# A change to a kernel

A Trainium2 kernel in Tile for eight cores. Each change is traced through the code before it is run; then its result is given, and at the end why.

## The inputs

From the reference program:

~~~python
D_MODEL = 2048
BATCH = 1
SEQ = 256
DEPTH = 1
RET_HEADS = 4
RET_HEAD_DIM = 256
RET_WIDTH = RET_HEADS * RET_HEAD_DIM
RET_CHUNK = 128
RET_ROPE_THETA = 10000.0
MOBA_HEADS = 8
MOBA_HEAD_DIM = 128
MOBA_WIDTH = MOBA_HEADS * MOBA_HEAD_DIM
MOBA_BLOCK = 256
MOBA_TOPK = 3
MOBA_Q_CHUNK = 64
ROPE_THETA = 500000.0
ROT_DIM = MOBA_HEAD_DIM // 4
D_FF = 5632
CONV_WIDTH = 3
EPS = 1e-6
IN_SIZES = (RET_WIDTH, RET_WIDTH, RET_WIDTH, RET_WIDTH,
            MOBA_WIDTH, MOBA_WIDTH, MOBA_WIDTH,
            D_MODEL, D_MODEL)
IN_TOTAL = sum(IN_SIZES)
kernel_name = "hybrid_retention_moba_convffn"
_drawn_inputs = setup_float32
def setup_float32(seed: int = 0) -> dict:
    key = jax.random.key(0)
    ks = jax.random.split(key, 14)
    f32 = jnp.float32
    def normal(k, shape, scale):
        return jax.random.normal(k, shape, f32) * scale
    def gain(k, shape):
        return 1.0 + 0.05 * jax.random.normal(k, shape, f32)
    return {
        "x": jax.random.normal(ks[0], (BATCH, SEQ, D_MODEL), f32),
        "attn_norm_w": gain(ks[1], (DEPTH, D_MODEL)),
        "w_in": normal(ks[2], (DEPTH, D_MODEL, IN_TOTAL), D_MODEL ** -0.5),
        "ret_norm_w": gain(ks[3], (DEPTH, RET_WIDTH)),
        "w_ret_up": normal(ks[4], (DEPTH, RET_WIDTH, D_MODEL), RET_WIDTH ** -0.5),
        "w_moba_up": normal(ks[5], (DEPTH, MOBA_WIDTH, D_MODEL), MOBA_WIDTH ** -0.5),
        "w_out": normal(ks[6], (DEPTH, D_MODEL, D_MODEL), D_MODEL ** -0.5),
        "ffn_norm_w": gain(ks[7], (DEPTH, D_MODEL)),
        "w_ffn_up": normal(ks[8], (DEPTH, D_MODEL, 2 * D_FF), D_MODEL ** -0.5),
        "conv_w": normal(ks[9], (DEPTH, CONV_WIDTH, 2 * D_FF), CONV_WIDTH ** -0.5),
        "conv_b": normal(ks[10], (DEPTH, 2 * D_FF), 0.01),
        "w_ffn_down": normal(ks[11], (DEPTH, D_FF, D_MODEL), D_FF ** -0.5),
        "final_norm_w": gain(ks[12], (D_MODEL,)),
    }
def setup_float32(seed=0):
    import zlib
    import numpy as np
    out = dict(_drawn_inputs(seed))
    spreads = {}
    factors = {'ret_norm_w': 3.491, 'conv_b': 8.0}
    for name, (base, spread) in spreads.items():
        noise = np.random.default_rng([zlib.crc32(name.encode()), seed]).standard_normal(out[name].shape)
        drawn = base * np.exp(spread * noise) if base else spread * noise
        out[name] = __import__('jax').numpy.asarray(drawn.astype(out[name].dtype))
    for name, factor in factors.items():
        out[name] = (out[name] * factor).astype(out[name].dtype)
    return out
def setup_inputs():
    return {k: jnp.asarray(v).astype(jnp.bfloat16) for k, v in setup_float32(0).items()}
~~~

## The kernel

This version passes the check below.

~~~python
import math
from contextlib import ExitStack
import ml_dtypes
import numpy as np
from concourse import bass, mybir
from concourse.libnrt import PhysicalAddress, logical_to_physical_core_id
from concourse.kernels.custom_comms.operand import DstId, remote_transfer
BF = mybir.dt.bfloat16
F32 = mybir.dt.float32
F16 = mybir.dt.float16
ACTF = mybir.ActivationFunctionType
ALU = mybir.AluOpType
AX = mybir.AxisListType
EPS = 1e-6
GROUPS = [list(range(8))]
CORES = ("core_a", "core_b", "hbm")
def input_shard_spec():
    return {
        "w_ret_up": (None, None, CORES),
        "w_moba_up": (None, None, CORES),
        "w_out": (None, None, CORES),
        "w_ffn_down": (None, CORES, None),
        "ret_norm_w": (None, CORES),
        "ffn_norm_w": (None, CORES),
        "final_norm_w": (CORES,),
    }
def _tables():
    f = (np.float32(10000.0) ** (-np.arange(0, 256, 2, dtype=np.float32) / np.float32(256))).astype(np.float64)
    hi = f[:, None] * 16.0 * np.arange(16)[None, :]
    lo = f[:, None] * np.arange(16)[None, :]
    rt = np.concatenate([0.25 * np.cos(hi), 0.25 * np.sin(hi), np.cos(lo), np.sin(lo)], 1).astype(np.float32)
    pos = np.arange(256, dtype=np.float32)
    f2 = np.float32(500000.0) ** (-np.arange(0, 32, 2, dtype=np.float32) / np.float32(32))
    ang2 = (pos[:, None] * f2[None, :]).T
    c2, s2 = np.cos(ang2).astype(np.float32), np.sin(ang2).astype(np.float32)
    rotm = np.concatenate([np.concatenate([c2, c2], 0), np.concatenate([-s2, s2], 0)], 1)
    lg = np.tile(np.log1p(-np.exp2(-5.0 - np.arange(4)))[None, :], (128, 1)).astype(np.float32)
    return np.concatenate([rt, lg], 1), rotm.astype(np.float32)
def _phys(arm):
    base = arm.logical - arm.logical % 8
    return [logical_to_physical_core_id(base + r, arm.node_id_4 & 1, trn_type="TRN2") for r in range(8)]
def kernel(tc, ins, outs):
    with ExitStack() as es:
        _body(es, tc, ins, outs[0])
def _body(es, tc, ins, out):
    nc = tc.nc
    FR = mybir.dt.float32r
    sb = es.enter_context(tc.sbuf_pool(name="sb", bufs=1))
    big = es.enter_context(tc.sbuf_pool(name="big", bufs=1))
    tmp = es.enter_context(tc.sbuf_pool(name="tmp", bufs=2))
    psp = es.enter_context(tc.psum_pool(name="psp", bufs=8))
    PE, V, S, G, SP = nc.tensor, nc.vector, nc.scalar, nc.gpsimd, nc.sync
    ET = mybir.EngineType
    def T(name, shape, dt=BF):
        return sb.tile(shape, dt, name=name)
    def bank(name, shape, dt=F32):
        return psp.tile(shape, dt, name=name, tag="b")
    def after(inst, target):
        tc.add_manual_dep(inst.ins, target.ins.name, mybir.DependencyInfo(mybir.DependencyClass.Sync, mybir.DependencyReason.DATA))
    rt, rotm = _tables()
    d_rt = nc.inline_tensor(rt, name="c_rt")
    d_rotm = nc.inline_tensor(rotm.astype(np.float16), name="c_rotm")
    x = ins["x"][0]
    w_in = ins["w_in"][0].rearrange("(k p) c -> p k c", p=128)
    w_up = ins["w_ffn_up"][0].rearrange("(k p) c -> p k c", p=128)
    Q1 = T("Q1", [128, 2, 256])
    K1 = T("K1", [128, 2, 256])
    VV = T("VV", [128, 2, 2, 128])
    RG = T("RG", [128, 2, 128])
    MQ = T("MQ", [128, 256])
    MK = T("MK", [128, 256])
    ag1r = T("ag1r", [128, 8, 256])
    ag1m = T("ag1m", [128, 8, 256])
    ag2 = [T(f"ag2_{t}", [128, 8, 2, 128]) for t in range(2)]
    ag3 = [T(f"ag3_{t}", [128, 8, 2, 128]) for t in range(2)]
    MV = T("MV", [128, 2, 128])
    agss = T("agss", [128, 8, 2], F32)
    ag5s = [T(f"ag5s_{t}", [128, 8, 4], F32) for t in range(2)]
    shared = [MV, Q1, K1, VV, RG, MQ, MK, ag1r, ag1m, *ag2, *ag3, agss, *ag5s]
    cc = es.enter_context(tc.collective(replica_groups=GROUPS, shared_outs=[t[:] for t in shared], sems=27))
    sems = list(cc.sems)
    es.enter_context(tc.manual_schedule(engines={ET.PE, ET.SP, ET.Activation, ET.DVE, ET.Pool}))
    wz = T("wz", [128, 128])
    V.memset(wz[:], 0.0)
    vt = T("vt", [128, 128])
    cvt = T("cvt", [128, 768])
    V.memset(vt[:], 0.0)
    V.memset(cvt[:], 0.0)
    def warm(n):
        wm = bank("wm", [128, 128])
        for i in range(n):
            PE.matmul(wm[:], wz[:], wz[:], start=True, stop=True)
    warm(23)
    idt = T("idt", [128, 2, 128])
    idb, trib = idt[:, 0, :], idt[:, 1, :]
    xs = big.tile([128, 2, 2048], BF, name="xs", tag="xs")
    def load_x(q, t, h):
        q.dma_start(out=xs[:, t, h * 1024:(h + 1) * 1024], in_=x[t * 128:(t + 1) * 128, h * 1024:(h + 1) * 1024])
    load_x(SP, 0, 0)
    V.memset(idt[:], 0.0)
    G.affine_select(out=idb, in_=idb, compare_op=ALU.not_equal, fill=1.0, base=0, pattern=[[-1, 128]], channel_multiplier=1)
    wact = T("wact", [128, 1], F32)
    S.activation(out=wact[:], in_=wz[:, 0:1], func=ACTF.Exp)
    pidv = V.partition_id()
    pidg = G.partition_id()
    G.affine_select(out=trib, in_=trib, compare_op=ALU.is_ge, fill=-1e30, base=0, pattern=[[-1, 128]], channel_multiplier=1)
    WIN = 3
    hist = []
    def load(out_, in_, hold=None, win=WIN):
        d = SP.dma_start(out=out_, in_=in_)
        if win and len(hist) >= win:
            after(d, hist[-win])
        if hold is not None:
            after(d, hold)
        hist.append(d)
        return d
    load_x(S, 1, 0)
    tab = big.tile([128, 2, 256], F32, name="tab", tag="f2b")
    rtt, dist = tab[:, 0, 0:68], tab[:, 1, :].bitcast(mybir.dt.int32)
    lgt = T("lgt", [128, 1], F32)
    S.dma_start(out=vt[0:16, :], in_=ins["attn_norm_w"][0].rearrange("(k c) -> k c", c=128))
    pid = SP.partition_id()
    par = pid % 2
    wbig = big.tile([128, 3, 16, 256], BF, name="wbig", tag="wbig")
    w1, w2, w3 = wbig[:, 0], wbig[:, 1], wbig[:, 2]
    off = pid * 128 + par * 896
    def load_w(w, o, js=range(4)):
        for j in js:
            ks = slice(4 * j, 4 * j + 4)
            load(w[:, ks, :], w_in[:, ks, bass.ds(o, 256)], win=None)
    load_w(w3, off + 4096, (0, 1))
    load_w(w1, off, (0,))
    load_x(SP, 0, 1)
    load_w(w1, off, (1,))
    load_x(SP, 1, 1)
    SP.dma_start(out=rtt, in_=d_rt[:, :])
    rotm_t = T("rotm", [32, 2, 256], F16)
    prm = wz
    SP.dma_start(out=rotm_t[:], in_=d_rotm[:, :].rearrange("p (a t) -> p a t", a=2))
    load_w(w3, off + 4096, (2, 3))
    load_w(w1, off, (2, 3))
    idf = T("idf", [128, 128], FR)
    V.tensor_copy(out=idf[:], in_=idb)
    for i in range(2):
        V.tensor_copy(out=prm[:, 16 * i:16 * i + 16], in_=idb[:, 16 - 16 * i:32 - 16 * i])
    load_w(w2, off + 2048)
    wmv = T("wmv", [128, 8, 256])
    xh = w3[:, 0:8, :]
    mvs = w3[:, 8:10, :].rearrange("p h (t c) -> p h t c", t=2)
    wgr = T("wgr", [128, 16, 256])
    wgm = T("wgm", [128, 16, 256])
    cw, cb = ins["conv_w"][0], ins["conv_b"]
    ca, cbo = pid * 704, pid * 704 + 5632
    xo = T("xo", [128, 2, 256])
    def stream(w, src, n, win=None):
        step = w.shape[1] // n
        for j in range(n):
            ks = slice(step * j, step * j + step)
            load(w[:, ks, :], src(ks), win=win[j] if win else WIN)
    wmu = T("wmu", [128, 8, 256])
    wru = T("wru", [128, 8, 256])
    for j in range(2):
        load(wmv[:, 4 * j:4 * j + 4, :], w_in[:, bass.ds(par * 8 + 4 * j, 4), bass.ds((pid - par) * 128 + 6144, 256)], win=4)
    stream(wgr, lambda ks: w_in[:, ks, bass.ds(pid * 256 + 7168, 256)], 4, (4, 4, 3, 3))
    stream(wgm, lambda ks: w_in[:, ks, bass.ds(pid * 256 + 9216, 256)], 4, (4, 3, 3, 3))
    stream(wmu, lambda ks: ins["w_moba_up"][0].rearrange("(k p) c -> p k c", p=128)[:, ks, :], 2)
    stream(wru, lambda ks: ins["w_ret_up"][0].rearrange("(k p) c -> p k c", p=128)[:, ks, :], 2)
    onf = T("onf", [128, 128], FR)
    V.memset(onf[:].bitcast(F32), 1.0)
    onb = T("onb", [128, 1])
    V.memset(onb[:], 1.0)
    mhalf = T("mhalf", [128, 2], F32)
    V.memset(mhalf[:], -0.5)
    def bcast(dst, src, pattern="R p f -> S p R f", rearrange=False):
        sem = sems.pop(0)
        kw = {"rearrange" if rearrange else "repeat": pattern}
        inc = cc.remote_dma_broadcast_einops(dst, src, remote_sem=sem, **kw)
        trig = cc.last_trigger
        cc.wait_inc(sem, inc, acquire=[dst])
        return trig
    def pair_send(plan, acquire):
        sem = sems.pop(0)
        for arm in tc.SwitchCoreId([mybir.EngineType.Pool], n=128):
            ph = _phys(arm)
            me = arm.logical % 8
            trs, e = [], 0
            for other, dst, src, n in plan(me % 2):
                pa = PhysicalAddress.from_phys(ph[me ^ 1] if other else ph[me])
                trs.append(remote_transfer(
                    dst_ids=[DstId(rid=arm.pa.rid, pnc=pa.pnc)], dma_engine_mask=((1 << n) - 1) << e,
                    remote_sem=sem.sem, src=src, dst=dst))
                e += n
            cc.remote_dma_fused(trs)
        cc.wait_inc(sem, 16, acquire=acquire)
    def rsqrt(dst, ssum, scale, n):
        v = tmp.tile([128, n], F32, name="rsq_v", tag="rsq_v")
        V.tensor_scalar(out=v[:], in0=ssum, scalar1=scale, scalar2=EPS, op0=ALU.mult, op1=ALU.add)
        G.tensor_tensor(out=dst, in0=v[:], in1=mhalf[:, 0:n], op=ALU.pow)
    def diags(col):
        dgs = []
        for t in range(2):
            dg = tmp.tile([128, 128], FR, name="dg", tag="dg")
            V.tensor_scalar(out=dg[:], in0=idf[:], scalar1=col[:, t:t + 1], scalar2=None, op0=ALU.mult)
            dgs.append(dg)
        return dgs
    def bcast_rows(dgs, name):
        ps = bank(name, [128, 256])
        for t in range(2):
            PE.matmul(ps[:, t * 128:(t + 1) * 128], onf[:], dgs[t][:], start=True, stop=True)
        return ps
    ropeh = T("ropeh", [128, 2, 256], F16)
    dect = T("dect", [128, 256], F16)
    hi = [rtt[:, 16 * i:16 * i + 16].unsqueeze(2).broadcast_to([128, 16, 16]) for i in range(2)]
    lo = [rtt[:, 16 * i:16 * i + 16].unsqueeze(1).broadcast_to([128, 16, 16]) for i in (2, 3)]
    rm = big.tile([128, 2, 16, 16], F32, name="rm", tag="rope")
    G.iota(dist, pattern=[[1, 256]], base=0, channel_multiplier=-1)
    G.dma_start(out=cvt[8:9, 0:128], in_=ins["ret_norm_w"][:, :])
    G.dma_start(out=cvt[9:11, 0:128], in_=ins["ffn_norm_w"][0].rearrange("(k c) -> k c", c=128))
    for i in range(4):
        row = (cw[i:i + 1] if i < 3 else cb)[0].rearrange("(h c) -> h c", h=2)
        G.dma_start(out=cvt[2 * i:2 * i + 2, 0:704], in_=row[:, bass.ds(pidg * 704, 704)])
    def rope_prod(i):
        G.tensor_tensor(out=rm[:, 0], in0=hi[i], in1=lo[0], op=ALU.mult)
        G.tensor_tensor(out=rm[:, 1], in0=hi[1 - i], in1=lo[1], op=ALU.mult)
    def rope_sum(i):
        G.tensor_tensor(out=ropeh[:, i, :], in0=rm[:, 0].rearrange("p a b -> p (a b)"), in1=rm[:, 1].rearrange("p a b -> p (a b)"),
                        op=(ALU.subtract, ALU.add)[i])
    rope_prod(0)
    rope_sum(0)
    pg = bank("pg", [128, 128])
    gn = T("gn", [128, 16], F32)
    xT = big.tile([128, 16, 256], BF, name="xT", tag="xT")
    ss = T("ss", [128, 2, 2], F32)
    q3p = bank("q3p", [128, 2, 256])
    trs = []
    def transposes(h, t):
        if t == 0:
            trs.extend(bank("tr", [128, 4, 256], BF) for _ in range(2))
        for kk in range(8):
            k = 8 * h + kk
            PE.transpose(trs[2 * h + kk // 4][:, kk % 4, t * 128:(t + 1) * 128], xs[:, t, k * 128:(k + 1) * 128], idb)
    def evac(j, n):
        for kk in range(4):
            k = 4 * j + kk
            if kk >= n:
                S.activation(out=xT[:, k, :], in_=trs[j][:, kk, :], func=ACTF.Copy, scale=gn[:, k:k + 1])
            else:
                V.tensor_scalar(out=xT[:, k, :], in0=trs[j][:, kk, :], scalar1=gn[:, k:k + 1], scalar2=None, op0=ALU.mult)
    def squares(h, t):
        junk = tmp.tile([128, 1024], BF, name="junk", tag="junk", bufs=1)
        S.activation(out=junk[:], in_=xs[:, t, h * 1024:(h + 1) * 1024], func=ACTF.Square, accum_out=ss[:, t, h:h + 1])
    def proj_T(ps, w, ks):
        for k in ks:
            for c in range(2):
                mm = PE.matmul(ps[:, c, :], w[:, k, c * 128:(c + 1) * 128], xT[:, k, :], start=(k == 0 and c == 0), stop=(k == 15 and c == 1))
        return mm
    def proj_N(ps, w, j):
        for kk in range(4):
            k = 4 * j + kk
            for t in range(2):
                PE.matmul(ps[:, t, :], xT[:, k, t * 128:(t + 1) * 128], w[:, k, :], start=(k == 0 and t == 0), stop=(k == 15 and t == 1))
    q1p = bank("q1p", [128, 2, 256])
    transposes(0, 0)
    PE.matmul(pg[:, 0:16], vt[:], idt[:, 0, 0:16], start=True, stop=True)
    V.tensor_copy(out=gn[:], in_=pg[:, 0:16])
    transposes(0, 1)
    for t in range(2):
        squares(0, t)
    evac(0, 4)
    evac(1, 0)
    proj_T(q3p, w3, (0, 1, 2, 4, 3, 5, 6, 7))
    proj_T(q1p, w1, range(4))
    transposes(1, 0)
    proj_T(q1p, w1, (4, 5, 6))
    transposes(1, 1)
    for t in range(2):
        squares(1, t)
    V.tensor_copy(out=lgt[:], in_=rtt[:, bass.ds(pidv // 2 + 64, 1)])
    S.activation(out=dect[:], in_=dist, func=ACTF.Exp, scale=lgt[:])
    evac(2, 4)
    sst = T("sst", [128, 2], F32)
    V.tensor_reduce(out=sst[:], in_=ss[:], axis=AX.X, op=ALU.add)
    rstd = T("rstd", [128, 2], F32)
    rsqrt(rstd[:], sst[:], 1.0 / 2048, 2)
    rope_prod(1)
    rope_sum(1)
    G.affine_select(out=dect[:], in_=dect[:], compare_op=ALU.is_ge, fill=0.0, base=0, pattern=[[1, 256]], channel_multiplier=-1)
    evac(3, 4)
    dgs = diags(rstd)
    proj_T(q1p, w1, (7,))
    proj_T(q3p, w3, range(8, 16))
    qs = T("qs", [128, 2, 256])
    S.activation(out=qs[:], in_=q3p[:], func=ACTF.Copy)
    proj_T(q1p, w1, range(8, 12))
    rsp = bcast_rows(dgs, "rsp")
    rsb = T("rsb", [128, 256], F32)
    S.activation(out=rsb[:], in_=rsp[:], func=ACTF.Copy)
    psw = bank("psw", [128, 2, 256])
    PE.matmul(psw[:], prm[:], qs[:], start=True, stop=True)
    t3 = [big.tile([32, 2, 256], F32, name=f"t3{a}", tag=f"f2{a}") for a in "ab"]
    for c in range(2):
        V.tensor_tensor(out=t3[0][:, c, :], in0=q3p[0:32, c, :], in1=rotm_t[:, 0, :], op=ALU.mult)
    for c in range(2):
        V.tensor_tensor(out=t3[1][:, c, :], in0=psw[0:32, c, :], in1=rotm_t[:, 1, :], op=ALU.mult)
        G.tensor_tensor(out=t3[0][:, c, :], in0=t3[0][:, c, :], in1=t3[1][:, c, :], op=ALU.add)
    qk3 = T("qk3", [128, 2, 256])
    for c in range(2):
        V.tensor_tensor(out=qk3[:, c, :], in0=q3p[:, c, :], in1=rsb[:], op=ALU.mult)
    rp = big.tile([128, 2, 256], F32, name="rope", tag="rope")
    for a in range(2):
        V.tensor_tensor(out=rp[:, a, :], in0=ropeh[:, a, :], in1=rsb[:], op=ALU.mult)
    for c in range(2):
        V.tensor_tensor(out=qk3[0:32, c, :], in0=t3[0][:, c, :], in1=rsb[0:32], op=ALU.mult)
    def plan3(p):
        d = MQ if p == 0 else MK
        return [(0, d[:], qk3[:, p], 8), (1, d[:], qk3[:, 1 - p], 8)]
    pair_send(plan3, [MQ[:], MK[:]])
    G.tensor_copy(out=xh, in_=xT[:, bass.ds((pidg % 2) * 8, 8), :])
    proj_T(q1p, w1, range(12, 16))
    qk1 = T("qk1", [128, 2, 256])
    t1 = big.tile([128, 2, 256], F32, name="t1", tag="f2a")
    t2 = big.tile([128, 2, 256], F32, name="t2", tag="f2b")
    for c in range(2):
        V.tensor_tensor(out=t1[:, c, :], in0=q1p[:, c, :], in1=rp[:, 0, :], op=ALU.mult)
        V.tensor_tensor(out=t2[:, c, :], in0=q1p[:, 1 - c, :], in1=rp[:, 1, :], op=ALU.mult)
    V.tensor_tensor(out=qk1[:, 0, :], in0=t1[:, 0, :], in1=t2[:, 0, :], op=ALU.subtract)
    V.tensor_tensor(out=qk1[:, 1, :], in0=t1[:, 1, :], in1=t2[:, 1, :], op=ALU.add)
    V.tensor_copy(out=xo[:], in_=xs[:, :, bass.ds(pidv * 256, 256)])
    def plan1(p):
        d = Q1 if p == 0 else K1
        return [(0, d[:], qk1[:], 8), (1, d[:], qk1[:], 8)]
    pair_send(plan1, [Q1[:], K1[:]])
    ms = bank("ms", [128, 384])
    w2p = bank("w2p", [128, 2, 256])
    for j in range(4):
        proj_N(w2p, w2, j)
    w2s = T("w2s", [128, 2, 2, 128])
    for t in range(2):
        S.activation(out=w2s[:, :, t, :], in_=w2p[:, t, :].rearrange("p (h c) -> p h c", h=2), func=ACTF.Copy, scale=rstd[:, t:t + 1])
    def plan2(p):
        if p == 0:
            return [(0, VV[:], w2s[:], 8), (1, VV[:, 0], w2s[:, 1], 4), (1, VV[:, 1], w2s[:, 0], 4)]
        return [(0, RG[:], w2s[:, 1], 8), (1, RG[:], w2s[:, 0], 8)]
    pair_send(plan2, [VV[:], RG[:]])
    PE.matmul(ms[:, 0:128], MQ[:, 0:128], MK[:, 0:128], start=True, stop=False)
    PE.matmul(ms[:, 128:384], MQ[:, 128:256], MK[:], start=False, stop=False)
    PE.matmul(ms[:, 0:128], idb, trib, start=False, stop=False)
    PE.matmul(ms[:, 256:384], idb, trib, start=False, stop=True)
    mx = T("mx", [128, 2], F32)
    V.reduce_max(out=mx[:, 0:1], in_=ms[:, 0:128], axis=AX.X)
    V.reduce_max(out=mx[:, 1:2], in_=ms[:, 128:384], axis=AX.X)
    sc = 128.0 ** -0.5
    nmx = T("nmx", [128, 2], F32)
    V.tensor_scalar(out=nmx[:], in0=mx[:], scalar1=-sc, scalar2=None, op0=ALU.mult)
    pexp = big.tile([128, 384], F32, name="pexp", tag="f2b")
    sm = T("sm", [128, 2], F32)
    S.activation(out=pexp[:, 0:128], in_=ms[:, 0:128], func=ACTF.Exp, bias=nmx[:, 0:1], scale=sc, accum_out=sm[:, 0:1])
    S.activation(out=pexp[:, 128:384], in_=ms[:, 128:384], func=ACTF.Exp, bias=nmx[:, 1:2], scale=sc, accum_out=sm[:, 1:2])
    rsm = T("rsm", [128, 2], F32)
    V.reciprocal(out=rsm[:], in_=sm[:])
    pb = T("pb", [128, 384])
    V.tensor_scalar(out=pb[:, 0:128], in0=pexp[:, 0:128], scalar1=rsm[:, 0:1], scalar2=None, op0=ALU.mult)
    V.tensor_scalar(out=pb[:, 128:384], in0=pexp[:, 128:384], scalar1=rsm[:, 1:2], scalar2=None, op0=ALU.mult)
    mvp = bank("mvp", [128, 2, 256])
    for k in range(8):
        for t in range(2):
            PE.matmul(mvp[:, t, :], xh[:, k, t * 128:(t + 1) * 128], wmv[:, k, :], start=(k == 0 and t == 0), stop=(k == 7 and t == 1))
    for t in range(2):
        S.activation(out=mvs[:, :, t, :], in_=mvp[:, t, :].rearrange("p (h c) -> p h c", h=2), func=ACTF.Copy, scale=rstd[:, t:t + 1])
    pair_send(lambda p: [(1, MV[:], mvs[:, 1 - p], 16)], [MV[:]])
    mv = w3[:, 10, :].rearrange("p (t c) -> p t c", t=2)
    sp_ = bank("sp_", [128, 384])
    for c in range(2):
        PE.matmul(sp_[:, 0:256], K1[:, c, 0:128], Q1[:, c, :], start=(c == 0), stop=False)
    for c in range(2):
        PE.matmul(sp_[:, 256:384], K1[:, c, 128:256], Q1[:, c, 128:256], start=False, stop=(c == 1))
    sT = T("sT", [128, 384])
    V.tensor_tensor(out=sT[:, 0:256], in0=sp_[:, 0:256], in1=dect[:], op=ALU.mult)
    V.tensor_tensor(out=sT[:, 256:384], in0=sp_[:, 256:384], in1=dect[:, 0:128], op=ALU.mult)
    tg = {}
    def gates():
        for name, wt in (("gr", wgr), ("gm", wgm)):
            gs = T(name + "s", [128, 2, 256])
            th = tg[name] = T(name + "t", [128, 2, 256])
            for c in range(2):
                gp = bank(name + "p", [128, 256])
                for k in range(16):
                    PE.matmul(gp[:], wt[:, k, c * 128:(c + 1) * 128], xT[:, k, :], start=(k == 0), stop=(k == 15))
                    yield
                V.tensor_tensor(out=gs[:, c, :], in0=gp[:], in1=rsb[:], op=ALU.mult)
                S.activation(out=th[:, c, :], in_=gs[:, c, :], func=ACTF.Tanh, scale=0.5)
    gen = gates()
    def fill(n):
        for _ in range(n):
            if next(gen, 1) is not None:
                break
    fill(2)
    pT = bank("pT", [128, 384], BF)
    for i in range(3):
        PE.transpose(pT[:, i * 128:(i + 1) * 128], pb[:, i * 128:(i + 1) * 128], idb)
    pTs = T("pTs", [128, 384])
    V.tensor_copy(out=pTs[:], in_=pT[:])
    rth = T("rth", [128, 2, 128])
    S.activation(out=rth[:], in_=RG[:], func=ACTF.Tanh, scale=0.5)
    gsl = T("gsl", [128, 2, 128])
    V.scalar_tensor_tensor(out=gsl[:], in0=rth[:], scalar=1.0, in1=RG[:], op0=ALU.add, op1=ALU.mult)
    fill(7)
    op_ = bank("op_", [128, 2, 256])
    PE.matmul(op_[:, 0, :], sT[:, 0:128], VV[:, :, 0, :], start=True, stop=False)
    PE.matmul(op_[:, 1, :], sT[:, 128:256], VV[:, :, 0, :], start=False, stop=False)
    PE.matmul(op_[:, 1, :], sT[:, 256:384], VV[:, :, 1, :], start=False, stop=True)
    rss = T("rss", [128, 2], F32)
    for t in range(2):
        junk = tmp.tile([128, 1024], BF, name="junk", tag="junk", bufs=1)
        S.activation(out=junk[:, 0:256], in_=op_[:, t, :], func=ACTF.Square, accum_out=rss[:, t:t + 1])
    rr = T("rr", [128, 2], F32)
    rsqrt(rr[:], rss[:], 1.0 / 256, 2)
    og = T("og", [128, 2, 128])
    for t in range(2):
        V.scalar_tensor_tensor(out=og[:, t, :], in0=op_[:, t, 0:128], scalar=rr[:, t:t + 1], in1=gsl[:, t, :], op0=ALU.mult, op1=ALU.mult)
    fill(19)
    pv = bank("pv", [128, 4])
    PE.matmul(pv[:], cvt[:, 0:128], idt[:, 0, 8:12], start=True, stop=True)
    vn = T("vn", [128, 3], F32)
    V.tensor_copy(out=vn[:], in_=pv[:, 0:3])
    rnh = T("rnh", [128, 1], F32)
    V.tensor_scalar(out=rnh[:], in0=vn[:, 0:1], scalar1=0.5, scalar2=None, op0=ALU.mult)
    ogp = bank("ogp", [128, 256], BF)
    for t in range(2):
        PE.transpose(ogp[:, t * 128:(t + 1) * 128], og[:, t, :], idb)
    payr = T("payr", [128, 256])
    pr = V.tensor_scalar(out=payr[:], in0=ogp[:], scalar1=rnh[:], scalar2=None, op0=ALU.mult)
    g1r = bcast(ag1r[:], payr[:])
    V.tensor_tensor(out=w3[:, 10, :], in0=MV[:].rearrange("p t c -> p (t c)"),
                    in1=w3[:, 8:10, :].rearrange("p h x -> p (h x)")[:, bass.ds((pidv % 2) * 256, 256)], op=ALU.add)
    fill(10)
    om = bank("om", [128, 256])
    PE.matmul(om[:, 0:128], mv[:, 0, :], pTs[:, 0:128], start=True, stop=False)
    PE.matmul(om[:, 128:256], mv[:, 0, :], pTs[:, 128:256], start=False, stop=False)
    PE.matmul(om[:, 128:256], mv[:, 1, :], pTs[:, 256:384], start=False, stop=True)
    paym = T("paym", [128, 256])
    pm = S.activation(out=paym[:], in_=om[:], func=ACTF.Copy)
    bcast(ag1m[:], paym[:])
    fill(99)
    wo = T("wo", [128, 16, 256])
    wu = T("wu", [128, 16, 1472])
    for j in range(4):
        ks = slice(4 * j, 4 * j + 4)
        load(wo[:, ks, :], ins["w_out"][0].rearrange("(k p) c -> p k c", p=128)[:, ks, :], hold=(None, pm)[j > 0])
    wuv = wu[:].rearrange("p (r e) f -> p e r f", e=2)
    w_upv = ins["w_ffn_up"][0].rearrange("(r e p) c -> p e r c", p=128, e=2)
    KS = [2 * r + e for e in range(2) for r in range(8)]
    def load_u(h, c0, c1, holds, cuts=((0, 0, 4), (0, 4, 8), (1, 0, 4), (1, 4, 8))):
        o = (ca, cbo)[h]
        for j, (e, r0, r1) in enumerate(cuts):
            load(wuv[:, e, r0:r1, 768 * h + c0:768 * h + c1], w_upv[:, e, r0:r1, bass.ds(o + c0, c1 - c0)], hold=holds[j] if j < len(holds) else None, win=4 if (h, c0, j) == (0, 0, 0) else WIN)
    xop = bank("xop", [128, 2, 256], BF)
    for c in range(2):
        for t in range(2):
            PE.transpose(xop[:, c, t * 128:(t + 1) * 128], xo[:, t, c * 128:(c + 1) * 128], idb)
    xoT = T("xoT", [128, 2, 256])
    S.activation(out=xoT[:], in_=xop[:], func=ACTF.Copy)
    xoW = T("xoW", [128, 2, 256])
    hfw = T("hfw", [128, 2], F32)
    V.tensor_scalar(out=hfw[:], in0=vn[:, 1:3], scalar1=0.5, scalar2=None, op0=ALU.mult)
    for c in range(2):
        S.activation(out=xoW[:, c, :], in_=xop[:, c, :], func=ACTF.Copy, scale=vn[:, 1 + c:2 + c])
    mg = [T(f"mg{t}", [128, 2, 128]) for t in range(2)]
    h2 = []
    def up_mm(ps, w, src, tk, c):
        for k in range(8):
            PE.matmul(ps[:], w[:, k, c * 128:(c + 1) * 128], src[:, k, tk], start=(k == 0), stop=(k == 7))
    def gated(dst, gate, ps, c, tk):
        V.scalar_tensor_tensor(out=dst[:, c, :], in0=gate[:, c, tk], scalar=1.0, in1=ps[:], op0=ALU.add, op1=ALU.mult)
    for t in range(2):
        tk = slice(t * 128, (t + 1) * 128)
        um, ur = [[bank(n, [128, 128]) for _ in range(2)] for n in ("um", "ur")]
        a1, a2 = [tmp.tile([128, 2, 128], F32, name=n, tag=n) for n in ("a1", "a2")]
        for c in range(2):
            up_mm(ur[c], wru, ag1r, tk, c)
            gated(a1, tg["gr"], ur[c], c, tk)
            up_mm(um[c], wmu, ag1m, tk, c)
            gated(a2, tg["gm"], um[c], c, tk)
            h2.append(V.tensor_tensor(out=mg[t][:, c, :], in0=a1[:, c, :], in1=a2[:, c, :], op=ALU.add))
            bcast(ag2[t][:, :, c, :], mg[t][:, c, :])
    x1 = [T(f"x1_{t}", [128, 2, 128], FR) for t in range(2)]
    x1w = [T(f"x1w{t}", [128, 2, 128]) for t in range(2)]
    ssx = T("ssx", [128, 2], F32)
    sxp = bank("sxp", [128, 2])
    h3 = []
    sqs = []
    for t in range(2):
        tk = slice(t * 128, (t + 1) * 128)
        yo = [bank("yo", [128, 128]) for _ in range(2)]
        def out_mm(c, e):
            for r in range(8):
                PE.matmul(yo[c][:], wo[:, 2 * r + e, c * 128:(c + 1) * 128], ag2[t][:, r, e, :], start=(r == 0 and e == 0), stop=(r == 7 and e == 1))
        out_mm(0, 0)
        out_mm(1, 0)
        for c in range(2):
            out_mm(c, 1)
            h3.append(V.scalar_tensor_tensor(out=x1w[t][:, c, :], in0=yo[c][:], scalar=hfw[:, c:c + 1], in1=xoW[:, c, tk], op0=ALU.mult, op1=ALU.add))
            bcast(ag3[t][:, :, c, :], x1w[t][:, c, :])
        for c in range(2):
            V.scalar_tensor_tensor(out=x1[t][:, c, :], in0=yo[c][:], scalar=0.5, in1=xoT[:, c, tk], op0=ALU.mult, op1=ALU.add)
        sq = tmp.tile([128, 2, 128], BF, name="sq", tag="sq")
        S.activation(out=sq[:], in_=x1[t][:], func=ACTF.Square)
        sqs.append(sq)
    s3 = T("s3", [128, 2], F32)
    r3 = T("r3", [128, 2], F32)
    r3b = T("r3b", [128, 256], F32)
    def norm3():
        V.tensor_reduce(out=s3[:], in_=agss[:].rearrange("p r t -> p t r"), axis=AX.X, op=ALU.add)
        rsqrt(r3[:], s3[:], 1.0 / 2048, 2)
        r3p = bcast_rows(diags(r3), "r3p")
        V.tensor_copy(out=r3b[:], in_=r3p[:])
    act = T("act", [128, 6, 256])
    def ffn_mm(lhs, up, t):
        for k in range(16):
            PE.matmul(up[:, t * 128:(t + 1) * 128], lhs(k), ag3[t][:, k // 2, k % 2, :], start=(k == 0), stop=(k == 15))
    post = []
    done = set()
    def finish(i):
        if i >= 0 and i not in done:
            done.add(i)
            post[i][2]()
    def ffn_post(up, idx, kind, k, late):
        u = tmp.tile([128, 258], BF, name="u", tag="u", bufs=3)
        cv = lambda s: vc[:, idx, s:s + 1]
        y = tmp.tile([128, 256], F32, name="y", tag="y", bufs=3)
        V.memset(u[:, 0:2], 0.0)
        if post:
            post[-1][0]()
        if late:
            finish(len(post) - 2)
            post[-1][1]()
            if post[-1][3] == "b":
                finish(len(post) - 1)
        V.tensor_tensor(out=u[:, 2:258], in0=up[:], in1=r3b[:], op=ALU.mult)
        S.activation(out=y[:], in_=u[:, 2:258], func=ACTF.Identity, bias=cv(3), scale=cv(2))
        if post and not late:
            post[-1][1]()
            finish(len(post) - 2)
        st = {}
        def tap1():
            V.scalar_tensor_tensor(out=y[:], in0=u[:, 1:257], scalar=cv(1), in1=y[:], op0=ALU.mult, op1=ALU.add)
        def tap0():
            o = y
            if kind != "a":
                o = st["z"] = tmp.tile([128, 256], BF, name="z", tag="z", bufs=2)
            n = 64 if kind == "t" else 0
            if kind != "b":
                V.scalar_tensor_tensor(out=y[0:n or 128], in0=u[0:n or 128, 0:256], scalar=cv(0)[0:n or 128], in1=y[0:n or 128], op0=ALU.mult, op1=ALU.add)
                th = st["th"] = tmp.tile([128, 256], F32, name="th", tag="th", bufs=2)
                S.activation(out=th[0:n or 128], in_=y[0:n or 128], func=ACTF.Tanh)
            if kind != "a":
                V.scalar_tensor_tensor(out=o[0:128 - n], in0=u[n:128, 0:256], scalar=cv(0)[n:128], in1=y[n:128], op0=ALU.mult, op1=ALU.add)
        def fin_():
            n = 64 if kind == "t" else 128
            if kind != "b":
                g = gs_[k] = tmp.tile([128, 256], BF, name="g", tag="g", bufs=5)
                V.scalar_tensor_tensor(out=g[0:n], in0=st["th"][0:n], scalar=1.0, in1=y[0:n], op0=ALU.add, op1=ALU.mult)
            if kind != "a":
                for p in range(0, 128, n):
                    (G if k < 2 else V).tensor_tensor(out=act[p:p + n, k, :], in0=gs_[k][0:n], in1=st["z"][0:n], op=ALU.mult)
        post.append((tap1, tap0, fin_, kind))
    def flush():
        finish(len(post) - 2)
        post[-1][0]()
        post[-1][1]()
        finish(len(post) - 1)
    def lhs_of(i, h):
        return lambda k: wu[:, k, 768 * h + i * 128:768 * h + (i + 1) * 128]
    gs_ = {}
    first = [bank("up", [128, 256]) for _ in range(4)]
    def row_sums():
        for t in range(2):
            for c in range(2):
                PE.matmul(sxp[:, t:t + 1], sqs[t][:, c, :], onb[:], start=(t == 0 and c == 0), stop=(t == 1 and c == 1))
        hs = V.tensor_copy(out=ssx[:], in_=sxp[:])
        bcast(agss[:], ssx[:])
        return hs
    vc = T("vc", [128, 11, 4], F32)
    def conv_params():
        cvp = bank("cvp", [128, 64])
        for i, c0 in enumerate((0, 128, 256, 384, 512, 640, 576)):
            PE.matmul(cvp[:, 8 * i:8 * i + 8], cvt[:, c0:c0 + 128], idt[:, 0, 0:8], start=(i == 0), stop=(i == 6))
        cvv = cvp[:, 0:56].rearrange("p (i s h) -> p i s h", s=4, h=2)
        for h in range(2):
            half = 0.5 if h == 0 else 1.0
            V.tensor_scalar(out=vc[:, 5 * h:5 * h + 5, :], in0=cvv[:, 0:5, :, h], scalar1=half, scalar2=None, op0=ALU.mult)
            V.tensor_scalar(out=vc[64 * h:64 * h + 64, 10, :], in0=cvv[64 * h:64 * h + 64, 5 + h, :, h], scalar1=half, scalar2=None, op0=ALU.mult)
    def first_mm(h, ts):
        r = None
        for t_ in ts:
            for k0 in range(0, 16, 4):
                for i in range(2):
                    for t in t_:
                        for k in KS[k0:k0 + 4]:
                            PE.matmul(first[2 * h + i][:, t * 128:(t + 1) * 128], lhs_of(i, h)(k), ag3[t][:, k // 2, k % 2, :],
                                      start=(k == 0 and t == 0), stop=(k == 15 and t == 1))
                if h == 0 and t_ == (0,) and k0 == 8:
                    r = row_sums()
                    conv_params()
                if h == 1 and k0 == 0:
                    norm3()
                    for i in range(2):
                        ffn_post(first[i], i, "a", i, False)
        return r
    load_u(0, 0, 256, [None, h2[1], h2[3], h3[0], h3[1]], ((0, 0, 4), (0, 4, 8), (1, 0, 4), (1, 4, 7), (1, 7, 8)))
    hs = first_mm(0, ((0,), (1,)))
    load_u(1, 0, 256, [h3[3], hs])
    for h in range(2):
        load_u(h, 256, 704, [])
    wd = big.tile([128, 6, 2048], BF, name="wd", tag="wbig")
    wdn = ins["w_ffn_down"][0]
    for k in range(5):
        load(wd[:, k, :], wdn[k * 128:(k + 1) * 128, :])
    for h in range(2):
        hs_ = slice(64 * h, 64 * h + 64)
        cs_ = slice(1024 * h, 1024 * h + 1024)
        load(wd[hs_, 5, cs_], wdn[640:704, cs_])
    fwb = T("fwb", [128, 256])
    SP.dma_start(out=fwb[:], in_=ins["final_norm_w"][:].partition_broadcast(128))
    first_mm(1, ((0, 1),))
    G.tensor_copy(out=wu[:, :, 704:768], in_=wu[:, :, 1408:1472])
    for i in range(2):
        ffn_post(first[2 + i], 5 + i, "b", i, False)
    def chunked(tiles, h):
        ps = [bank("up", [128, 256]) for _ in tiles]
        for k0 in range(0, 16, 4):
            for j, i in enumerate(tiles):
                for t in range(2):
                    for k in KS[k0:k0 + 4]:
                        PE.matmul(ps[j][:, t * 128:(t + 1) * 128], lhs_of(i, h)(k), ag3[t][:, k // 2, k % 2, :],
                                  start=(k == 0 and t == 0), stop=(k == 15 and t == 1))
        for j, i in enumerate(tiles):
            ffn_post(ps[j], 5 * h + i, "ab"[h], i, False)
    chunked((2, 3, 4), 0)
    chunked((2, 3), 1)
    for kind, i in (("t", 5), ("b", 4)):
        up = bank("up", [128, 256])
        for t in range(2):
            ffn_mm(lhs_of(i, kind == "b"), up, t)
        ffn_post(up, 10 if kind == "t" else 5 + i, kind, i, False)
    flush()
    S.activation(out=wact[:], in_=onb[:], func=ACTF.Sqrt)
    P = (((0, 256),), ((0, 128), (128, 64), (192, 64)))
    sndb = big.tile([128, 2, 2048], BF, name="sndb", tag="xs")
    otb = big.tile([128, 2, 8, 256], BF, name="otb", tag="xT")
    fin = T("fin", [128, 2], F32)
    fs = T("fs", [128, 2, 4], F32)
    V.memset(fs[:], 0.0)
    V.memset(fs[:, :, 3:4], 256 * EPS)
    x2w = big.tile([128, 2, 256], BF, name="x2w", tag="rope")
    wdv = wd[:].rearrange("p k (s f) -> p k s f", s=8)
    nsq = [0, 0]
    def part(buf, o, w):
        return buf[:, 8 * o:8 * o + 8 * w].rearrange("p (s f) -> p s f", s=8)
    rs4 = [[part(ag2[t][:].rearrange("p r c f -> p (r c f)"), o, w) for o, w in P[t]] for t in range(2)]
    ag5 = (ag1r, ag1m)
    grps = {}
    def down_mm(t, u, ks, first=False, last=False, sel=None):
        o, w = P[t][u]
        n = 4 if w <= 128 else 2
        if (t, u) not in grps:
            grps[t, u] = [bank("dp", [128, n, w]) for _ in range(8 // n)]
        dps = grps[t, u]
        for i in sel or range(8 // n):
            for k in ks:
                PE.matmul(dps[i][:], act[:, k, t * 128:(t + 1) * 128], wdv[:, k, i * n:(i + 1) * n, o:o + w],
                          start=first and k == ks[0], stop=last and k == ks[-1])
    def down_half(*tus, first=False):
        for t, u in tus:
            o, w = P[t][u]
            n = 4 if w <= 128 else 2
            if (t, u) not in grps:
                grps[t, u] = [bank("dp", [128, n, w]) for _ in range(8 // n)]
            for i in range(4 // n):
                for h in range(2):
                    j = i + 4 // n * h
                    rows = slice(64 * h, 64 * h + 64)
                    PE.matmul(grps[t, u][j][:], act[rows, 5, t * 128:(t + 1) * 128], wdv[rows, 5, j * n:(j + 1) * n, o:o + w],
                              start=u > 0, stop=False)
    def send(t, u, share=False):
        o, w = P[t][u]
        n = 4 if w <= 128 else 2
        dst = part(sndb[:, t], o, w)
        for i, dp in enumerate(grps[t, u]):
            if share and i % 2 == 0:
                V.tensor_copy(out=dst[:, i * n:(i + 1) * n], in_=dp[:])
            else:
                S.activation(out=dst[:, i * n:(i + 1) * n], in_=dp[:], func=ACTF.Copy)
        bcast(rs4[t][u], dst, "R p S f -> S p R f", rearrange=True)
    asum = big.tile([128, 2, 128], FR, name="asum", tag="f2a")
    def gather(t, u, lo, hi, last):
        c, o = lo // 128, P[t][u][0]
        x2 = bank("x2", [128, hi - lo])
        PE.matmul(x2[:], x1[t][:, c, :], idf[:, lo - c * 128:hi - c * 128], start=True, stop=False)
        if t == 0:
            PE.matmul(x2[:], idf[:], asum[:, c, :], start=False, stop=True)
        else:
            for r in range(8):
                PE.matmul(x2[:], idb, rs4[t][u][:, r, lo - o:hi - o], start=False, stop=(r == 7))
        junk = tmp.tile([128, 1024], BF, name="junk", tag="junk", bufs=1)
        def square():
            S.activation(out=junk[:, 0:hi - lo], in_=x2[:], func=ACTF.Square, accum_out=fs[:, t, nsq[t]:nsq[t] + 1])
            nsq[t] += 1
        if last:
            square()
            bcast(ag5s[t][:], fs[:, t, :])
        V.scalar_tensor_tensor(out=x2w[:, t, lo:hi], in0=x2[:], scalar=2048.0 ** 0.5, in1=fwb[:, lo:hi], op0=ALU.mult, op1=ALU.mult)
        bcast(ag5[t][:, :, lo:hi], x2w[:, t, lo:hi])
        if not last:
            square()
    def scale(t):
        fsum = T(f"fsum{t}", [128, 1], F32)
        frt = T(f"frt{t}", [128, 1], F32)
        S.activation(out=tmp.tile([128, 1024], BF, name="junk", tag="junk", bufs=1)[:, 0:32], in_=ag5s[t][:].rearrange("p r o -> p (r o)"), func=ACTF.Copy, accum_out=fsum[:])
        S.activation(out=frt[:], in_=fsum[:], func=ACTF.Sqrt)
        return lambda: V.reciprocal(out=fin[:, t:t + 1], in_=frt[:])
    def store(t, cuts):
        f = fin[:, t:t + 1]
        for lo, mid, hi in cuts:
            if mid < hi:
                S.activation(out=otb[:, t, mid:hi], in_=ag5[t][:, mid:hi], func=ACTF.Copy, scale=f)
            V.tensor_scalar(out=otb[:, t, lo:mid], in0=ag5[t][:, lo:mid], scalar1=f, scalar2=None, op0=ALU.mult)
    def write(t, lo, hi, hold=None):
        d = SP.dma_start(out=out[0, t * 128:(t + 1) * 128, lo * 256:hi * 256], in_=otb[:, t, lo:hi].rearrange("p s f -> p (s f)"))
        if hold is not None:
            after(d, hold)
    A, B, C, D = (0, 0), (1, 0), (1, 1), (1, 2)
    down_mm(*A, (0, 1, 2), first=True)
    down_mm(*A, (3,))
    down_half(A)
    down_mm(*A, (4,), last=True)
    send(*A, share=True)
    for c in range(2):
      with nc.allow_low_precision(reason="fp32r is 4-byte storage for the exact-identity matmul"):
        V.tensor_reduce(out=asum[:, c, :], in_=rs4[0][0][:, :, 128 * c:128 * c + 128].rearrange("p s f -> p f s"), axis=AX.X, op=ALU.add)
    down_mm(*B, (0, 1, 2, 3), first=True)
    down_half(B, C, D)
    down_mm(*B, (4,), last=True)
    send(*B)
    down_mm(*C, (0, 1, 2, 3, 4), last=True)
    send(*C)
    gather(*A, 0, 128, False)
    down_mm(*D, (0, 1, 2, 3, 4), last=True, sel=(0,))
    gather(*A, 128, 256, True)
    down_mm(*D, (0, 1, 2, 3, 4), last=True, sel=(1,))
    send(*D)
    inv = scale(0)
    gather(*B, 0, 128, False)
    gather(*C, 128, 192, False)
    inv()
    store(0, ((0, 2, 2),))
    store(0, ((2, 5, 5),))
    write(0, 0, 5)
    gather(*D, 192, 256, True)
    store(0, ((5, 7, 8),))
    write(0, 5, 8)
    scale(1)()
    store(1, ((0, 2, 2),))
    write(1, 0, 2)
    store(1, ((2, 5, 5),))
    write(1, 2, 5)
    store(1, ((5, 7, 8),))
    write(1, 5, 8)
~~~

## The check

Each version is built for the chip and then run in the instruction-level simulator with its race detector on. The run must end, and the outputs must be finite and agree with the reference within bounds. A version can fail by a data race, a semaphore race, a deadlock, NaN or inf, wrong values, a read of memory that it has not written, or a refusal by the build. The simulator fills memory that was never written with NaN and refuses most reads of bytes that still belong to an earlier tile. Tile gives a tile its slot at its first write; tiles of one tag take their slots in the order in which the code first writes them, while other ready work may be reordered; a deadlock over slots is found when the kernel is built.

## Change 1, to the kernel above

~~~diff
--- before.py
+++ after.py
@@ -645,7 +645,7 @@
         ffn_post(up, 10 if kind == "t" else 5 + i, kind, i, False)
     flush()
     S.activation(out=wact[:], in_=onb[:], func=ACTF.Sqrt)
-    P = (((0, 256),), ((0, 128), (128, 64), (192, 64)))
+    P = (((0, 256),), ((0, 128), (128, 96), (224, 32)))
     sndb = big.tile([128, 2, 2048], BF, name="sndb", tag="xs")
     otb = big.tile([128, 2, 8, 256], BF, name="otb", tag="xT")
     fin = T("fin", [128, 2], F32)
@@ -660,31 +660,34 @@
     rs4 = [[part(ag2[t][:].rearrange("p r c f -> p (r c f)"), o, w) for o, w in P[t]] for t in range(2)]
     ag5 = (ag1r, ag1m)
     grps = {}
-    def down_mm(t, u, ks, first=False, last=False, sel=None):
+    NS = {256: 2, 128: 4, 96: 4, 32: 8}
+    def group(t, u):
+        w = P[t][u][1]
+        if (t, u) not in grps:
+            grps[t, u] = [bank("dp", [128, NS[w], w]) for _ in range(8 // NS[w])]
+        return grps[t, u]
+    def down_mm(t, u, ks, first=False, last=False):
         o, w = P[t][u]
-        n = 4 if w <= 128 else 2
-        if (t, u) not in grps:
-            grps[t, u] = [bank("dp", [128, n, w]) for _ in range(8 // n)]
-        dps = grps[t, u]
-        for i in sel or range(8 // n):
+        n = NS[w]
+        for i, dp in enumerate(group(t, u)):
             for k in ks:
-                PE.matmul(dps[i][:], act[:, k, t * 128:(t + 1) * 128], wdv[:, k, i * n:(i + 1) * n, o:o + w],
+                PE.matmul(dp[:], act[:, k, t * 128:(t + 1) * 128], wdv[:, k, i * n:(i + 1) * n, o:o + w],
                           start=first and k == ks[0], stop=last and k == ks[-1])
-    def down_half(*tus, first=False):
+    def down_half(*tus):
         for t, u in tus:
             o, w = P[t][u]
-            n = 4 if w <= 128 else 2
-            if (t, u) not in grps:
-                grps[t, u] = [bank("dp", [128, n, w]) for _ in range(8 // n)]
+            n = min(NS[w], 4)
             for i in range(4 // n):
                 for h in range(2):
                     j = i + 4 // n * h
                     rows = slice(64 * h, 64 * h + 64)
-                    PE.matmul(grps[t, u][j][:], act[rows, 5, t * 128:(t + 1) * 128], wdv[rows, 5, j * n:(j + 1) * n, o:o + w],
+                    dps = group(t, u)
+                    dst = dps[j][:] if len(dps) > 1 else dps[0][:, j * n:(j + 1) * n]
+                    PE.matmul(dst, act[rows, 5, t * 128:(t + 1) * 128], wdv[rows, 5, j * n:(j + 1) * n, o:o + w],
                               start=u > 0, stop=False)
     def send(t, u, share=False):
         o, w = P[t][u]
-        n = 4 if w <= 128 else 2
+        n = NS[w]
         dst = part(sndb[:, t], o, w)
         for i, dp in enumerate(grps[t, u]):
             if share and i % 2 == 0:
@@ -745,18 +748,18 @@
     down_mm(*C, (0, 1, 2, 3, 4), last=True)
     send(*C)
     gather(*A, 0, 128, False)
-    down_mm(*D, (0, 1, 2, 3, 4), last=True, sel=(0,))
+    down_mm(*D, (0, 1))
     gather(*A, 128, 256, True)
-    down_mm(*D, (0, 1, 2, 3, 4), last=True, sel=(1,))
+    down_mm(*D, (2, 3, 4), last=True)
     send(*D)
     inv = scale(0)
     gather(*B, 0, 128, False)
-    gather(*C, 128, 192, False)
+    gather(*C, 128, 224, False)
     inv()
     store(0, ((0, 2, 2),))
     store(0, ((2, 5, 5),))
     write(0, 0, 5)
-    gather(*D, 192, 256, True)
+    gather(*D, 224, 256, True)
     store(0, ((5, 7, 8),))
     write(0, 5, 8)
     scale(1)()
~~~

### Trace

1. The hunks, in order.
 - `P`: the second-half split becomes (0,128), (128,96), (224,32). It feeds `part`, `rs4`, the `sndb` slices, the `dp` shapes and the `wdv` columns.
 - `NS` and `group`: the slots per bank become 2, 4, 4, 8 for widths 256, 128, 96, 32. PSUM tag "b" is allocated through `group`.
 - `down_mm`: iterates over `group(t, u)`; `sel` is gone.
 - `down_half`: `n = min(NS[w], 4)`. With only one bank, the destination is a slice of `dps[0]`.
 - `send`: `n = NS[w]`.
 - Schedule: D runs k=(0,1), then (2,3,4). The gathers on C and D use 128..224 and 224..256.

2. Do the new ranges tile the columns? 128+96+32 = 256. `part(buf, 128, 96)` takes elements 1024..1792 and `part(buf, 224, 32)` takes 1792..2048. Each is reshaped as 8 slots of 96 or 32. The `ag2[1]` view has 8·2·128 = 2048 elements per partition, so the last slice ends exactly at its end. Nothing overlaps.

3. Do the bank shapes fit 2 KiB? A: 2·256·4 = 2048. B: 4·128·4 = 2048. C: 4·96·4 = 1536. D: 8·32·4 = 1024. A and B are as before. The matmul widths are 512, 512, 384 and 256 columns, all within the 512-column limit for one output.

4. Are there enough slots? The pool has 8. A takes 4, B takes 2 and C takes 2, which makes 8. D's single tile comes next and reuses a slot from an earlier tile. A's four were sent by `send(*A, share=True)`, whose copies precede `down_half(B, C, D)` in program order and do not depend on D. B's tiles are first written in `down_mm(*B, ...)`, before C and D in `down_half`. The `x2` tiles follow D. D now needs one bank where it needed two, so pressure falls and no cycle appears.

5. Gather indices. For `gather(*C, 128, 224, False)`: c = 1, o = 128, `idf[:, 0:96]`, `rs4[1][1][:, r, 0:96]`. For `gather(*D, 224, 256, True)`: c = 1, o = 224, `idf[:, 96:128]`, `rs4[1][2][:, r, 0:32]`. Both match the `x2` widths of 96 and 32. `nsq[1]` counts B, C, D as 0, 1, 2, so column 3 still holds `256 * EPS`. The number of `bcast` calls, hence of popped semaphores, is unchanged.

6. `down_mm` without `sel`. For A: n = 2, four banks, slots i·2..i·2+2. For B and C: n = 4, two banks. For D: n = 8, one bank, i = 0, slots 0..8. The two D calls have `first=False`, and only the second has `last=True`. The k set is 0,1 then 2,3,4, so each appears once. The `send` of D writes `dst[:, 0:8]` from one tile. These agree.

7. `down_half` by hand.
 - A: n = 2, i in 0,1. The order is j = 0, 2, 1, 3, each a separate bank, with `start` False because u = 0. The preceding `down_mm` with `first=True` opened those banks.
 - B: n = 4, i = 0. j = 0 goes to bank 0 and j = 1 to bank 1, with `start` False.
 - C: the same, with `start` True in each of its two banks.
 - D: `n = min(8, 4)` = 4, i = 0, h = 0 then 1, j = h, and `len(dps)` is 1. The destinations are `dps[0][:, 0:4]` and `dps[0][:, 4:8]`, columns 0..127 and 128..255 of ONE bank.

8. Can D's two matmuls be in flight together? For h = 0, lhs and rhs are `act[0:64, 5, ...]` and `wdv[0:64, 5, 0:4, 224:256]`. For h = 1 they are rows 64:128 and slots 4:8. The contraction occupies partitions 0..63 and then 64..127, which are different row tiles of the array. The Trainium skill's TensorE page says matmuls in distinct row groups run concurrently, with starts about 4 ns apart. The two are neighbours on the PE queue: no instruction sits between them, and no semaphore joins them. Both write all 128 output partitions, so all four quadrants of the bank are shared.

9. Does queue order close this? The PSUM page of the Trainium skill says different row tiles may not access one bank at the same time, and that software must synchronise them. It reports a `PSUM_COLLISION` from 4 fp32 columns per matmul, even though matmuls otherwise land in program order. Here there are 128 columns each. Tile adds no wait for this pair: two TensorE instructions get queue order only, which does not cover different row tiles. In the code before the change every h pair went to two different banks (j = i versus i + 4//n), so the exposure is new. Disjoint columns do not help, since the rule is by bank and quadrant. The suspicion stands: an unordered bank conflict between the D pair.

10. Written bits of the same bank. `start=u > 0` is True for both D halves, because u = 2. The first matmul sets the bits for columns 0..127. The second carries `first_mm`, whose zero region is the whole 2 KiB bank on the quadrants written, so the bits of columns 0..127 are cleared while their data stay. Next, `down_mm(*D, (0, 1))` with `start` False at k = 0 finds columns 0..127 clear and overwrites them. It adds on columns 128..255. The k = 5 term of slots 0..3 is therefore lost on every core, whatever the timing.

11. Size of that loss. It covers 64 of 704 rows of the down projection per core, for columns 224..255 of output blocks 0..3 and tokens 128..255. In those elements about a third of the FFN term's standard deviation goes missing. On a chip the values stay finite and wrong.

12. Could `down_mm` on D collide with the halves too? Its K is 128, so it occupies all row groups, including those of both halves, and it is not a concurrent partner in a separate row tile. The pair in step 8 is the only such one. C's halves use separate banks, so each `start` there clears only its own bank.

13. Ranking. Two faults come from the single D bank. The two adjacent half-array matmuls meet in one bank with nothing to order them, and this is met as they execute with the race detector on. On a chip the cleared bits give wrong values. Slots, shapes, ranges and semaphores all close. The forecast is a failure first seen as a PSUM bank conflict between two row tiles, with the cleared bits as the fallback should the detector not cover that pair.

Verdict before the run: it fails with a data race (chance of passing: 4 in 100).

### Result

The version failed with a data race.

~~~text
concourse.bass_interp.WorkerRaceCondition: Worker process crashed during simulation: 1 (exit code 1), 2 (exit code 1), 3 (exit code 1), 4 (exit code 1), 5 (exit code 1), 6 (exit code 1), 7 (exit code 1), 8 (exit code 1)
Worker 1 raised bass_rust.PsumBankConflict: PSUM bank conflict (core 0): PE WRITE(dp_1967) and the earlier PE WRITE(dp_1967) both use PSUM bank 7, partitions 0-31, and nothing orders them: the earlier instruction is PE instruction #1574 and engine PE is only synchronized with PE instructions through #1542. PSUM collision: two Tensor Engine matmuls from different row tiles (stationary operands at SBUF partitions 0 and 64, tiling mode 64x128) write the same PSUM bank quadrant (partitions 0-127 and 0-127) without ordering. The PE array runs different row tiles of one tiling mode concurrently; on  [cut]
Prior Instruction I-1968 :  PE Matmult wait:S[DVE_88]>=156 out=[dt.float32@dp_1967_set:[[256, 128], [1, 128]]] in=[dt.bfloat16@wd_1473_set+10464:[[12288, 64], [256, 4], [1, 32]], dt.bfloat16@act_1367_set+1408:[[1536, 64], [1, 128]]] start_tensor_calc=True stop_tensor_calc=False tile_size=(64, 128) tile_position=(0, 0) ldweights=False  layer=timed_kernel
Current Instruction I-1969 :  PE Matmult out=[dt.float32@dp_1967_set+128:[[256, 128], [1, 128]]] in=[dt.bfloat16@wd_1473_set+797920:[[12288, 64], [256, 4], [1, 32]], dt.bfloat16@act_1367_set+99712:[[1536, 64], [1, 128]]] start_tensor_calc=True stop_tensor_calc=False tile_size=(64, 128) tile_position=(64, 0) ldweights=False  layer=timed_kernel
Prior Instruction Traceback:
File "kernel.py", line 44, in kernel
_body(es, tc, ins, outs[0])
File "kernel.py", line 745, in _body
down_half(B, C, D)
File "kernel.py", line 686, in down_half
PE.matmul(dst, act[rows, 5, t * 128:(t + 1) * 128], wdv[rows, 5, j * n:(j +
~~~

## Trying a fix

Steps 8 and 9 found this: I-1968 and I-1969, row tiles 0 and 64, are D's halves in dp_1967. The cut message's bank 7 exists once because `NS` has `32: 8`. Two banks order by separation, and also end step 10's bit clearing; a wait alone would not.

~~~diff
--- before.py
+++ after.py
@@ -661,5 +661,5 @@
     ag5 = (ag1r, ag1m)
     grps = {}
-    NS = {256: 2, 128: 4, 96: 4, 32: 8}
+    NS = {256: 2, 128: 4, 96: 4, 32: 4}
     def group(t, u):
         w = P[t][u][1]
~~~

D gets two tiles of 4·32 fp32, so each half opens its own bank, and both `down_mm` calls add k = 0..4 there. Tag "b" again sees 4 + 2 + 2 + 2 tiles in the order of the passing kernel, D waiting for A's copies, so no new slot cycle appears. The 96- and 32-column sends and gathers close on paper but are untried beyond the first fault; that is the remaining risk, and a small one. Chance of passing: 90 in 100.

The patched version passed the check.

The run confirms that the version with `32: 4` passes; it was not run on a chip. The patch cures the fault: D's halves write different banks, and each `start` clears only its own. The two banks do not order the halves, as the note before the patch has it: the halves may still run together, and they no longer meet in one bank. What `32: 8` made single was D's tile, which lay in bank 7. It gives up D's single bank. The 96/32 split and the k = (0, 1), (2, 3, 4) schedule stay. The `dps[0]` slice in `down_half` is now unused. It would bring the bank conflict back if a width again had one bank, and the cleared bits too where `u > 0`.

## Why change 1 failed

The deciding rule is printed in the message and on the Trainium skill's PSUM page: TensorE matmuls from different row tiles of one tiling mode may not write one bank quadrant at once, and queue order does not separate them.

In the passing kernel, `j = i + 4 // n * h` gave each half its own bank. On a chip the skill states error 1004 at four or more fp32 columns per matmul; here there are 128.

The trace in hindsight. The forecast was right. Steps 7 to 9 decided it, and they hold.

The result settles the doubt in step 13 whether the detector covers such a pair: it does. The second fault, step 10, never showed, because the run stopped first. The message does show `start_tensor_calc=True` on both instructions.

To carry over. When a change merges two PSUM banks into one, check whether partial-K matmuls from different row tiles now write one quadrant of that bank with nothing to order them. Check also whether a `start=True` there clears written bits that a later matmul without `start` needs in order to add to an earlier sum.
